# A change to a kernel

A Trainium2 kernel in raw Bass. Each change is traced through the code before it is run; then its result is given, and at the end why.

## The inputs

From the reference program:

~~~python
D_MODEL = 1024
BATCH = 1
SEQ = 512
DEPTH = 1
CTX_LEN = 256
GRID_W = 64
EPS = 1e-6
CHUNK = 128
A_GROUPS = 8
A_WIDTH = 1024
A_GROUP_DIM = A_WIDTH // A_GROUPS
N_HEADS = 16
N_KV_HEADS = 4
HEAD_DIM = 64
B_WIDTH = N_HEADS * HEAD_DIM
KV_WIDTH = N_KV_HEADS * HEAD_DIM
WINDOW = 128
BLOCK = 128
ROPE_BASE = 10000.0
N_EXPERTS = 16
CAPACITY_FACTOR = 2
D_EXPERT = 2048
OFF_U = 0
OFF_VA = OFF_U + A_WIDTH
OFF_Q = OFF_VA + A_WIDTH
OFF_K = OFF_Q + B_WIDTH
OFF_VB = OFF_K + KV_WIDTH
OFF_GATE = OFF_VB + KV_WIDTH
IN_COLS = OFF_GATE + 2 * D_MODEL
N_META = 16
N_DIR = 2
RWKV_HEADS = 8
RWKV_WIDTH = RWKV_HEADS * HEAD_DIM
DECAY_LORA = 64
ICL_LORA = 64
GATE_LORA = 160
LNX_EPS = 64e-5
ATTN_Q_HEADS = 8
ATTN_KV_HEADS = 2
ATTN_GROUP = ATTN_Q_HEADS // ATTN_KV_HEADS
ATTN_Q_WIDTH = ATTN_Q_HEADS * HEAD_DIM
ATTN_KV_WIDTH = ATTN_KV_HEADS * HEAD_DIM
Q_BLOCK = 128
ROPE_THETA = 10000.0
AXIS_DIM = HEAD_DIM // 2
AXIS_FREQS = AXIS_DIM // 2
D_FF = 4 * D_MODEL
NORM_EPS = 1e-6
def setup_inputs(seed=0):
    out = dict(first_inputs(seed))
    for name, value in second_inputs(seed + 1).items():
        if name != "x":
            out[name + "_2"] = value
    for name, value in third_inputs(seed + 2).items():
        if name != "x":
            out[name + "_3"] = value
    return out
def setup_inputs(seed=0):
    import zlib
    import numpy as np
    out = dict(_drawn_inputs(seed))
    spreads = {}
    factors = {'norm1_g': 2.829,
     'b_merge_gate': 8.0,
     'gmlp_ln_g': 4.497,
     'gmlp_ln_b': 8.0,
     'b_spatial': 8.0,
     'attn_sink': 64.0,
     'norm2_g': 3.139,
     'k_norm_g_2': 2.892,
     'pre_norm_3': 8.0,
     'post_norm_3': 8.0,
     'even_conv_b_3': 64.0,
     'ret_gn_3': 200.0,
     'q_a_norm_3': 8.0,
     'kv_a_norm_3': 8.0}
    for name, (base, spread) in spreads.items():
        noise = np.random.default_rng([zlib.crc32(name.encode()), seed]).standard_normal(out[name].shape)
        drawn = base * np.exp(spread * noise) if base else spread * noise
        out[name] = __import__('jax').numpy.asarray(drawn.astype(out[name].dtype))
    for name, factor in factors.items():
        out[name] = (out[name] * factor).astype(out[name].dtype)
    return out
~~~

## The kernel

This version passes the check below. Parts that the changes do not touch are left out, as marked.

~~~python
from contextlib import ExitStack, contextmanager
import numpy as np
import concourse.bass as bass
from concourse import mybir
ALU = mybir.AluOpType
ACT = mybir.ActivationFunctionType
AX = mybir.AxisListType
F32 = mybir.dt.float32
I32 = mybir.dt.int32
P = 128
D = 1024
KC = D // P
# ... lines 13 to 23 left out
NBLK = 9
# ... lines 25 to 54 left out
    before = np.where(a[None] >= a[:, None], 0, neg)
    after = np.where(a[None] <= a[:, None], 0, neg)
# ... lines 57 to 60 left out
    before = [p < f, p > f]
# ... lines 62 to 83 left out
def columns(parts):
    at, where = 0, {}
    for name, a in parts:
        where[name] = (at, at + a.shape[1])
        at += a.shape[1]
    return where, at
# ... lines 90 to 97 left out
        self.sem, self.base, self.sent = sem, 0, 0
    def add(self, by):
        self.sent += by
        return by
# ... lines 102 to 108 left out
        self.engine, self.count = engine, count
# ... lines 110 to 128 left out
        self.psum = ctx.enter_context(nc.psum_tensor("banks", [P, BANKS * 512], F32))
        self.bank = [self.psum[:, 512 * i:512 * i + 512] for i in range(BANKS)]
# ... lines 131 to 145 left out
        self.side = [{k: count(f"side{i}_{k}") for k in ("squared", "summed", "kept", "rooted", "inverse", "spread", "chunk", "shifted", "step")}
                     for i in range(6)]
# ... lines 148 to 165 left out
        self.tiles, self.named, self.issued, self.done = [], {}, 0, 0
# ... lines 167 to 175 left out
        at = self.pcols[name] + i
        return self.param[rows, at:at + 1]
    def use_params(self, which, at=0):
        first = at
# ... lines 180 to 209 left out
        self.slot, self.turn, self.before, last, turns = [], [], [], {}, [0] * slots
# ... lines 211 to 245 left out
class DenseStage:
    def __init__(self, core, jobs, banks=range(BANKS), before=(), lanes=(), loads=(), pool_too=False):
        self.pool_too, self.later = pool_too, 0
        self.core, self.banks, self.before, self.lanes, self.loads = core, list(banks), before, lanes, loads
        self.ready = {}
        self.emptied = {"act": core.read_act, "dve": core.read_dve}
        self.work, self.units, self.first = [], [], {}
        count, full, nb = {"act": 0, "dve": 0}, 0, len(self.banks)
        for name, groups_for in jobs:
            self.first[name] = len(self.units)
            for c0, cw, group in core.named[name]:
                todo = list(groups_for(c0, cw))
                gs = []
                for i, (m, nn, operands, by, evict, *post) in enumerate(todo):
# ... lines 260 to 262 left out
                    unit = dict(m=m, nn=nn, operands=operands, by=by, evict=evict, post=post[0] if post else None, nth=count[by],
                                used=group[-1][0] + 1 if last else None, full=full, bank=core.bank[self.banks[at % nb]],
                                old=self.units[at - nb] if at >= nb else None)
# ... lines 266 to 272 left out
    def after(self, name, i, other, j, by=1):
        self.ready[self.first[name] + i] = [lambda pe, k: self.wait_evicted(pe, other, j + by * k)]
    def wait_evicted(self, engine, name, i):
        unit = self.units[self.first[name] + i]
        sem = self.emptied[unit["by"]]
        engine.wait_ge(sem.sem, sem.at(unit["nth"]))
    def tensor(self, pe):
        core = self.core
        at = 0
        for group, gs in self.work:
            kcs = sum(kc for _, _, kc, _ in group)
            for n, kk0, kc, cw in group:
                core.weight_ready(pe, n)
                w = core.ring_tile(n)
                for i, u in enumerate(gs):
                    out = u["bank"][0:u["m"], 0:u["nn"]]
                    if kk0 == 0 and u["old"]:
                        freed = self.emptied[u["old"]["by"]]
                        pe.wait_ge(freed.sem, freed.at(u["old"]["nth"]))
# ... lines 292 to 305 left out
        core = self.core
# ... lines 307 to 334 left out
        core = self.core
# ... lines 336 to 388 left out
def units_of(x, tokens, read, by="act", post=None, first=0):
# ... lines 390 to 402 left out
class Norm(Side):
    def __init__(self, core, sems, x, kc, tokens, squares, out, gain, n, eps=1e-6, shift=None, square=None, post=None, banks=(0, 2, 6),
                 keep=None, root_at=32):
        self.parted = False
        self.core, self.s, self.x, self.kc, self.tokens, self.squares, self.out = core, core.side[sems], x, kc, tokens, squares, out
        self.gain, self.n, self.eps, self.shift, self.square, self.post = gain, n, eps, shift, square, post
        self.wide = min(4, kc) if kc != 3 else 2
        bank = lambda i: core.psum[:, 512 * i:]
        self.part, self.sums, self.spread = bank(banks[0])[:, 0:tokens], bank(banks[1]), bank(banks[2])[:, 0:tokens]
# ... lines 412 to 414 left out
        sem = self.s["shifted" if self.shift else "chunk"]
# ... lines 416 to 426 left out
        core, s, mm, tokens = self.core, self.s, self.core.nc.tensor.matmul, self.tokens
# ... lines 428 to 444 left out
        core, s, mm, tokens = self.core, self.s, self.core.nc.tensor.matmul, self.tokens
# ... lines 446 to 453 left out
        core, s, nc, tokens = self.core, self.s, self.core.nc, self.tokens
# ... lines 455 to 464 left out
        ins = root(core, self.root[:, 0:full], self.sums[:, 0:full], self.n, self.eps)
# ... lines 466 to 480 left out
        core, s, nc, tokens = self.core, self.s, self.core.nc, self.tokens
# ... lines 482 to 489 left out
        ins = nc.vector.reciprocal(self.root[:, 0:full], self.root[:, 0:full])
# ... lines 491 to 544 left out
class TwoNorms(Side):
    def __init__(self, core, sems, x, squares, gain_squared, gain, out, keeps, root, meta=None):
        self.core, self.s, self.x, self.squares, self.gain_squared, self.gain, self.out = core, core.side[sems], x, squares, gain_squared, gain, out
        self.keeps, self.meta = keeps, meta
        self.part, self.sums, self.second = core.bank[0:2], core.bank[2], core.bank[3]
        self.first, self.both, self.spread_meta = core.bank[5], core.bank[7], core.bank[6][:, SEQ - META:SEQ]
# ... lines 551 to 554 left out
        core, s, mm = self.core, self.s, self.core.nc.tensor.matmul
# ... lines 556 to 581 left out
        core, s, nc = self.core, self.s, self.core.nc
# ... lines 583 to 628 left out
class NormAgain(Side):
    def __init__(self, core, sems, x, root, gain, out):
        self.core, self.s, self.x, self.gain, self.out = core, core.side[sems], x, gain, out
# ... lines 632 to 636 left out
        core, s, mm, ident = self.core, self.s, self.core.nc.tensor.matmul, self.core.c("common", "ident")
# ... lines 638 to 649 left out
class HeadNorm(Side):
    def __init__(self, core, sems, x, chunks, tokens, squares, keep, sel, pick, per, n, eps, gain, out, banks, root, first=None,
                 after=None, scale=None, floor=None):
        self.after, self.scale, self.floor = after, scale, floor
        self.core, self.s, self.x, self.chunks, self.tokens, self.squares, self.keep = core, core.side[sems], x, chunks, tokens, squares, keep
        self.sel, self.pick, self.per, self.n, self.eps, self.gain, self.out, self.root = sel, pick, per, n, eps, gain, out, root
        self.groups = [range(c, min(c + 4, chunks)) for c in range(0, chunks, 4)]
        bank = lambda i: core.psum[:, 512 * i:]
        self.part, self.sums, self.spread = bank(banks[0])[:, 0:tokens], bank(banks[1]), [bank(b)[:, 0:tokens] for b in banks[2:]]
        self.first = first
        tiles = token_tiles(tokens)
        self.col = lambda t, c: (t * chunks + c) * per
    def pe(self, pe):
        core, s, mm, tokens, per = self.core, self.s, self.core.nc.tensor.matmul, self.tokens, self.per
        for i, cs in enumerate(self.groups):
# ... lines 665 to 696 left out
        core, s, nc, tokens = self.core, self.s, self.core.nc, self.tokens
        for i, cs in enumerate(self.groups):
# ... lines 699 to 711 left out
        ins = root(core, self.root[:, 0:self.col(full, 0)], self.sums[:, 0:self.col(full, 0)], self.n, self.eps)
# ... lines 713 to 719 left out
        core, s, nc, tokens = self.core, self.s, self.core.nc, self.tokens
# ... lines 721 to 733 left out
        for at in roots:
# ... lines 735 to 745 left out
class Centre(Side):
    def __init__(self, core, sems, x, chunks, tokens, sel, n, banks):
        self.core, self.s, self.x, self.chunks, self.tokens, self.sel, self.n = core, core.side[sems], x, chunks, tokens, sel, n
        self.sums = [core.psum[:, 512 * b:512 * b + tokens] for b in banks]
    def pe(self, pe):
        core, s = self.core, self.s
# ... lines 752 to 769 left out
class Rope(Side):
    def __init__(self, core, sems, x, chunks, tokens, rot, cos, sin, banks, tmp, first=None):
        self.core, self.s, self.x, self.chunks, self.tokens = core, core.side[sems], x, chunks, tokens
        self.rot, self.cos, self.sin, self.first, self.running = rot, cos, sin, first, {}
# ... lines 774 to 776 left out
        core, s = self.core, self.s
# ... lines 778 to 790 left out
        core, s, nc = self.core, self.s, self.core.nc
# ... lines 792 to 810 left out
        self.side, self.n = side, n
# ... lines 812 to 817 left out
class Exchange(Side):
    def __init__(self, core, sems, x, out, chunks, tokens, banks, first):
        self.core, self.s, self.x, self.out, self.chunks, self.tokens, self.first = core, core.side[sems], x, out, chunks, tokens, first
        self.swapped = [core.psum[:, 512 * b:512 * b + tokens] for b in banks]
    def pe(self, pe):
        core, s = self.core, self.s
        for c in range(self.chunks):
            self.first(pe, c)
            if c >= len(self.swapped):
                pe.wait_ge(s["chunk"].sem, s["chunk"].at(c - len(self.swapped) + 1))
# ... lines 828 to 835 left out
    def dve(self, dve):
        s = self.s
        for c in range(self.chunks):
            dve.wait_ge(s["spread"].sem, s["spread"].at(c + 1))
            self.core.nc.vector.tensor_copy(self.out[:, c, 0:self.tokens],
                                            self.swapped[c % len(self.swapped)]).then_inc(s["chunk"].sem, s["chunk"].add(1))
            yield
def token_groups(x, tokens, c, cw, read, by, c0=0):
# ... lines 844 to 847 left out
def copy_to(core, dst):
    def read(eng, ps, ch, t0, t1):
        to = dst[0:ps.shape[0], ch, t0:t1]
        if eng == "act":
            return core.nc.scalar.copy(to, ps)
        return core.nc.vector.tensor_copy(to, ps)
    return read
def root(core, out, sums, n, eps):
    return core.nc.scalar.activation(out, sums, ACT.Sqrt, scale=1.0 / n, bias=core.eps[eps][0:out.shape[0]])
# ... lines 857 to 866 left out
        self.tensor, self.at = tensor, at
# ... lines 868 to 870 left out
def attention(core, pairs, scale, rows, probs, dv, base=0, gate=None, rest=None):
    nc, ident = core.nc, core.c("common", "ident")
    n, width = len(pairs), rows[0].shape[1] // 2
    row = [[r[:, h * width:(h + 1) * width] for h in range(2)] for r in rows]
# ... lines 875 to 877 left out
        core.att[k] for k in ("s_ready", "s_read", "m_ready", "e_ready", "n_ready", "t_ready", "t_read", "o_ready", "o_read"))
# ... lines 879 to 882 left out
    with core.stage() as block:
        @block.tensor
        def _(pe):
# ... lines 886 to 927 left out
            def values(i):
# ... lines 929 to 933 left out
                def product(h, b):
                    v, kp = heads[h][4][b]
                    at = 512 * h + b * P if b < 4 else TAIL + P * h
                    to = out[64 * h:64 * h + 64, 0:m] if one_pass else out[:, P * h:P * h + m]
                    return nc.tensor.matmul(to, v, (probs if b < 4 else rest)[i % 2][0:kp, at:at + m], start=b == 0, stop=b == len(heads[h][4]) - 1)
# ... lines 939 to 1039 left out
        self.core, self.rows, self.bank, self.at, self.evicted, self.slots = core, rows, bank, at, evicted, slots
    def pe(self, pe):
        core, mm = self.core, self.core.nc.tensor.matmul
# ... lines 1043 to 1059 left out
        self.core, self.va, self.u, self.ws, self.bsB, self.mixed, self.consts, self.sums, self.square = core, va, u, ws, bsB, mixed, consts, sums, square
        self.banks, self.u_ready, self.va_ready = [core.bank[b] for b in banks], u_ready, va_ready
        self.mean, self.var = core.small[:, 24:28], core.small[:, 28:32]
    def pe(self, pe):
        core, m, mm = self.core, self.core.mix, self.core.nc.tensor.matmul
# ... lines 1065 to 1083 left out
        core, m, nc = self.core, self.core.mix, self.core.nc
# ... lines 1085 to 1104 left out
        core, m, nc = self.core, self.core.mix, self.core.nc
# ... lines 1106 to 1147 left out
        self.core, self.silu, self.kept, self.i = core, silu, kept, i
# ... lines 1149 to 1151 left out
        self.bank = banks[len(uses) % len(banks)]
# ... lines 1153 to 1156 left out
        core = self.core
# ... lines 1158 to 1168 left out
        core = self.core
# ... lines 1170 to 1183 left out
        tt, step = self.products.core.nc.vector.tensor_tensor, Chain(dve, self.count)
# ... lines 1185 to 1198 left out
def first_block(core):
    nc, dram = core.nc, core.dram
    X, H, S2, S3, S4, S5, S6 = [s[:, :].rearrange("p (k t) -> p k t", k=KC) for s in core.slab]
    x, h = X[:, :, META:], H[:, :, 0:SEQ]
    flat = [s[:, :] for s in core.slab]
# ... lines 1204 to 1226 left out
    core.weight_limit = core.expert_tile + SLOTS - 1
# ... lines 1228 to 1237 left out
            sp.dma_start(core.area[:, 0:width], dram["first"]).then_inc(at_tables.sem, 16)
# ... lines 1239 to 1408 left out
    both = lambda t, p: t[:, 2 * p:2 * p + 2, :]
# ... lines 1410 to 1455 left out
class RouterInputs(Side):
    def __init__(self, core, wr, gain, shift, gained, row, bank):
        self.core, self.s, self.wr, self.gain, self.shift, self.gained, self.row, self.bank = core, core.side[0], wr, gain, shift, gained, row, bank
    def pe(self, pe):
        pe.wait_ge(self.core.loaded.sem, self.core.loaded.at(16))
        for k in range(KC):
            last = self.core.nc.tensor.matmul(self.bank, self.shift[:, k:k + 1].broadcast_to([P, P]), self.wr[:, k, :], start=k == 0, stop=k == KC - 1)
        last.then_inc(self.s["summed"].sem, self.s["summed"].add(1))
        yield
    def dve(self, dve):
# ... lines 1466 to 1469 left out
        nc.vector.tensor_tensor(self.gained[:, :, 0:EXPERTS], self.wr, self.gain.unsqueeze(2).broadcast_to([P, KC, EXPERTS]), ALU.mult)
# ... lines 1471 to 1473 left out
class Router(Side):
    def __init__(self, core, x, squares, gained, row, outputs):
        self.core, self.x, self.squares, self.gained, self.row, self.outputs, self.s = core, x, squares, gained, row, outputs, core.side[1]
# ... lines 1477 to 1552 left out
    def dve(self, dve):
        core, nc, s = self.core, self.core.nc, self.s
        aff, r, tmax, left, by_expert = self.aff, self.r, self.tmax, self.left, self.by_expert
        by_token = lambda t: t.unsqueeze(2).broadcast_to([P, 4, EXPERTS])
# ... lines 1557 to 1561 left out
        step(nc.vector.tensor_tensor(aff, aff, self.row.unsqueeze(1).broadcast_to([P, 4, EXPERTS]), ALU.add))
        step(nc.vector.tensor_reduce(tmax[:, 0:4], aff, AX.X, ALU.max))
        nc.vector.tensor_tensor(aff, aff, by_token(tmax[:, 0:4]), ALU.subtract).then_inc(core.v2a.sem, core.v2a.add(1))
        dve.wait_ge(core.a2v.sem, core.a2v.at(1))
        step(nc.vector.tensor_reduce(tmax[:, 4:8], aff, AX.X, ALU.add))
# ... lines 1567 to 1579 left out
def experts(core, x, xtok, rank, aff, iota, gain, shift):
# ... lines 1581 to 1598 left out
    ahead_of = [(core.slab[0].rearrange("p (k t) -> p k t", k=KC)[:, :, 0:META], core.dram["meta"]),
                (core.use_params("p2", columns([(n, np.zeros((1, w))) for n, w in PARAMS["p1"]])[1]), core.dram["p2"]),
                (core.area[:, 0:columns(masks)[1]], core.dram["second"])]
# ... lines 1602 to 1605 left out
    with core.stage() as block:
# ... lines 1607 to 1740 left out
        def _(dve):
            def pick(i):
                mine = slice(2 * i, 2 * i + 2)
                by_expert = lambda t: t.rearrange("p t (e s) -> p t e s", e=2)
                all4 = lambda t: t[:, :, mine].unsqueeze(3).broadcast_to([P, 4, 2, CAP])
# ... lines 1746 to 1748 left out
                slots = iota.unsqueeze(1).unsqueeze(1).broadcast_to([P, 4, 2, CAP])
# ... lines 1750 to 1770 left out
            def add(i):
                for ch in range(KC):
                    dve.wait_ge(moe["comb_full"].sem, moe["comb_full"].at(KC * i + ch + 1))
                    if i >= 1:
                        dve.wait_ge(moe["added"].sem, moe["added"].at(KC * (i - 1) + ch + 1))
                    nc.vector.scalar_tensor_tensor(out=x[:, ch, :], in0=CB[ch % 2][:, :], scalar=core.mod[:, 40 + ch, 0:1], in1=x[:, ch, :],
                                                   op0=ALU.mult, op1=ALU.add).then_inc(moe["added"].sem, moe["added"].add(1))
# ... lines 1778 to 1842 left out
class Gates(Side):
    def __init__(self, core, sems, z, weights, g, tokens, shifted):
        self.core, self.s, self.z, self.weights, self.g, self.tokens, self.shifted = core, core.side[sems], z, weights, g, tokens, shifted
        self.units = [(c, a, b) for c in range(4) for a, b in splits_of(tokens)]
    def pe(self, pe):
# ... lines 1848 to 1850 left out
        for i, (c, a, b) in enumerate(self.units):
# ... lines 1852 to 1857 left out
    def act(self, act):
# ... lines 1859 to 1864 left out
        for i, (c, a, b) in enumerate(self.units):
# ... lines 1866 to 1868 left out
    def dve(self, dve):
        for _ in range(len(self.units) + 1):
            yield
def second_block(core):
    nc, dram = core.nc, core.dram
    X, H, S2, S3, S4, S5, S6 = [s.rearrange("p (k t) -> p k t", k=KC) for s in core.slab]
# ... lines 1875 to 1896 left out
    norms = TwoNorms(core, 0, X[:, :, META:], S6[:, :, 0:SEQ], gains[:, 0:8], gains[:, 8:16], H[:, :, META:],
                     [core.rstd[:, 0:SEQ], core.slab[4][:, 0:SEQ]], small[:, 32:48],
                     (X[:, :, 0:META], H[:, :, 0:META], meta_gain, core.work[:, 2 * RW:2 * RW + KC * META].rearrange("p (k t) -> p k t", k=KC)))
# ... lines 1900 to 1928 left out
    goes_on = core.area[:, columns(second_constants())[1]:][:, 0:WIDE]
# ... lines 1930 to 1979 left out
    again = NormAgain(core, 0, X, small[:, 32:48], lambda k: core.col("mix_g", k), H)
# ... lines 1981 to 1995 left out
    def outputs_first(side, last, n):
        pe_steps = side.pe
# ... lines 1998 to 2000 left out
        side.pe = steps
# ... lines 2002 to 2043 left out
    added = lambda dve, p: nc.vector.tensor_tensor(pair_of(X, 2 * p), raw[p % 2], pair_of(X, 2 * p), ALU.add)
    SevenStage(core, [SevenProducts(core, "wo2", lambda k, a, b: ga[:, 4 * k:4 * k + 4, a:b], T, core.slab[5], Carve(core.slab[6]), lambda p: raw[p % 2],
                                    added, "dve", behind=lambda act, p: nc.scalar.activation(pair_of(S3, 2 * p), pair_of(X, 2 * p), ACT.Square))]).run()
# ... lines 2047 to 2056 left out
    loads = [(p3, dram["p3"]), (core.area[:, 0:columns(consts)[1]], dram["third"]), (where.bitcast(I32), dram["positions"].partition_broadcast(P))]
    normed = Norm(core, 0, X, KC, T, S3, H, lambda c: core.col("ffn_g", c), D)
    flat = Carve(spare[:, :, :].rearrange("p k c -> p (k c)"))
    normed_h = core.side[0]["chunk"]
# ... lines 2061 to 2063 left out
    down = DeepProducts(core, "ff2", hidden, T, X, S6, H, ring4, core.rstd[:, 0:T // 2], Carve(core.work), up)
    SevenStage(core, [up, down], before=[normed], loads=loads, lanes=[(10, [Angles(core, 1, where, core.work[:, SEQ:2 * SEQ], len(loads))])]).run()
class SevenStage(DenseStage):
    def __init__(self, core, parts, before=(), lanes=(), loads=(), banks=range(BANKS), pool_too=False):
        self.core, self.parts, self.before, self.lanes, self.loads, self.pool_too = core, parts, before, lanes, loads, pool_too
        self.units = range(sum(4 * part.count for part in parts)) if pool_too else ()
# ... lines 2070 to 2080 left out
class SevenProducts:
# ... lines 2082 to 2123 left out
    def follow(self, done, uses, banks):
# ... lines 2125 to 2135 left out
        totals.update(product=7 * new - finals, sums=0 if self.sums_of else 1, plain=4 * self.plain, plain_read=4 * self.plain, rows=self.count if self.post else 0,
# ... lines 2137 to 2144 left out
    def product_done(self, engine, p, which):
# ... lines 2146 to 2148 left out
        else:
            before = sum(7 - pair[2] for pair in self.pairs[self.plain:p])
            self.after(engine, "product", before + self.ORDER.index(which) + 1)
# ... lines 2152 to 2163 left out
    def product(self, bank, a, b):
        mm, h = self.core.nc.tensor.matmul, self.h
        if self.rows:
            for t in range(2):
                for k in range(h):
                    last = mm(bank[:, t, :], b[:, k, t * P:(t + 1) * P], a[:, k, :], start=k == 0, stop=k == h - 1)
            return last
        for k in range(h):
            last = mm(bank, a[:, k, :], b[:, k, :], start=k == 0, stop=k == h - 1)
        return last
    def pe(self, pe, before):
# ... lines 2175 to 2196 left out
        for p in range(self.plain, self.count):
# ... lines 2198 to 2203 left out
            for at, which in enumerate(self.ORDER):
# ... lines 2205 to 2209 left out
                last = self.product(self.bank[p, which], a, b)
                if which == 3 and final:
                    last.then_inc(core.weight_used.sem, 1)
                else:
                    self.done(last, "product")
# ... lines 2215 to 2341 left out
class DeepProducts:
# ... lines 2343 to 2365 left out
    def product_done(self, engine, i, which):
        if which == 3:
            engine.wait_ge(self.core.weight_used.sem, self.tiles[i][2] + 1)
        else:
            s = self.core.deep["product"]
# ... lines 2371 to 2375 left out
    def pe(self, pe, before):
# ... lines 2377 to 2379 left out
        for i, (q, t, tile, A) in enumerate(self.tiles):
# ... lines 2381 to 2384 left out
            for at, which in enumerate(self.order(i)):
# ... lines 2386 to 2388 left out
                if q and t == 0:
                    after("read", 7 * (q - 1) + self.order(1).index(which) + 1)
# ... lines 2391 to 2400 left out
                else:
                    last.then_inc(s["product"].sem, s["product"].add(1))
                yield
    def act(self, act):
# ... lines 2405 to 2409 left out
        for q in range(4):
            act.wait_ge(s["read"].sem, s["read"].at(7 * q + 7))
            nc.scalar.activation(self.squares[:, 2 * q:2 * q + 2, :], self.out[:, 2 * q:2 * q + 2, :], ACT.Square)
    def dve(self, dve):
# ... lines 2414 to 2442 left out
        for i, (q, t, tile, A) in enumerate(self.tiles):
            X = lambda a, b: self.out[:, 2 * q + a, self.halves[b][0]:self.halves[b][1]]
# ... lines 2445 to 2447 left out
            for at, which in enumerate(self.order(i)):
# ... lines 2449 to 2461 left out
                if t:
                    if which == 4:
                        done(add(X(1, 0), P_(4)), "read")
                    if which == 1:
                        done(nc.vector.tensor_copy(s1, P_(1)), "read")
                        dve.wait_ge(s["read"].sem, s["read"].at(7 * q + 2))
                        add(X(0, 0), s1)
                    if which == 6:
                        done(tt(u2, P_(6), s1, ALU.add), "read")
                        dve.wait_ge(s["read"].sem, s["read"].at(7 * q + 3))
                        add(X(0, 1), u2)
                    if which == 7:
                        done(tt(u3, P_(7), u2, ALU.add), "read")
                        dve.wait_ge(s["read"].sem, s["read"].at(7 * q + 4))
                        add(X(1, 0), u3)
                        add(X(1, 1), u3)
                    if which == 2:
                        done(add(X(0, 0), P_(2)), "read")
                    if which == 5:
                        step(add(X(0, 1), P_(5)))
                        done(add(X(1, 1), P_(5)), "read")
                    if which == 3:
                        done(add(X(0, 1), P_(3)), "read")
# ... lines 2485 to 2500 left out
class RwkvStream:
    def __init__(self, core, i, square, early, late):
        self.AB = core.psum[:, 1024 * i:1024 * i + 1024].rearrange("p (b c) -> p b c", b=2)
        self.flat = core.psum[:, 1024 * i:1024 * i + 1024]
        self.to_act, self.to_dve, self.act_read, self.dve_read, self.dve_step, self.scaled, self.masked = core.tile[i]
        units = lambda t: t.rearrange("p (u t) -> p u t", u=4)
        take = Carve(square)
        self.both = take(512)
        self.DT, self.D = units(self.both[:, 0:256]), units(self.both[:, 256:512])
        self.X, self.M, self.NT, self.raw = (units(take(256)) for _ in range(4))
        self.AU = units(take(512))
        take = Carve(early)
        self.AUin, self.VT = units(take(512)), take(P)
# ... lines 2514 to 2519 stand in the diff
        m = {name: homes[name](size) for name, size in sizes.items()}
        self.AR, self.BK = (m[n].rearrange("p (d j t) -> p d j t", d=2, j=2) for n in ("AR", "BK"))
        self.G, self.Hs = (m[n].rearrange("p (d b c) -> p d b c", d=2, c=64) for n in ("G", "H"))
        self.Rhat, self.Vp = m["Rhat"].rearrange("p (d t) -> p d t", d=2), m["Vp"]
        self.PC = m["PC"].rearrange("p (d b) -> p d b", d=2)
# ... lines 2525 to 2533 left out
LEVELS = (2, 4, 8, 16, 32)
TO_ACT, TO_DVE, ACT_READ, DVE_READ = len(LEVELS) + 2, len(LEVELS) + 2, len(LEVELS) + 2, len(LEVELS) + 3
# ... lines 2536 to 2567 left out
class Factors(Side):
# ... lines 2569 to 2646 left out
    def dve(self, dve):
# ... lines 2648 to 2651 left out
        both_dirs = lambda t: t.unsqueeze(1).broadcast_to([P, 2, T])
# ... lines 2653 to 2703 left out
def recurrence(core, pieces, streams, factors, ahead):
    nc, ident, eye64 = core.nc, core.c("common", "ident"), core.c("common", "eye64")
    head = core.c("common", "head")
    T, L, LAST = TOK2, len(LEVELS), NBLK - 1
    halves = splits_of(T)
    masks = lambda n: core.c("second", n).rearrange("p (d t) -> p d t", d=2)
    strict, upto = masks("strict"), masks("upto")
    level = {b: masks(f"level{b}") for b in (1, 2, 4, 8, 16, 32)}
    half = [slice(0, 64), slice(64, P)]
    home = lambda u, c: half[c]
    away = lambda u, c: half[1 - c] if u else half[c]
# ... lines 2715 to 2720 stand in the diff
            if c0 <= c < c0 + n:
                return pieces[p], slice(t0 + LB * (c - c0), t0 + LB * (c - c0) + LB)
    scan_bank = core.bank[6]
    r = core.rwkv
    plan = RwkvPlan(len(pieces), len(streams))
    pre_at, scan_at = [], []
# ... lines 2727 to 2745 left out
    with core.stage() as block:
# ... lines 2747 to 2752 left out
        def _(pe):
# ... lines 2754 to 2773 left out
            def tiles(st, start, jobs):
                yield from idle_until(0, start)
                for i, parts in enumerate(jobs):
                    W, cs = P, range(2)
                    act_read = lambda n: pe.wait_ge(st.act_read.sem, st.act_read.at(ACT_READ * i + n))
                    dve_read = lambda n: pe.wait_ge(st.dve_read.sem, st.dve_read.at(DVE_READ * i + n))
                    def products(pairs_of, target=lambda u, c: half[c]):
                        for j, lhsT, rhs in pairs_of:
                            for d in range(2):
                                for c in cs:
                                    for h in range(2):
                                        w, tok = tokens_of(parts, c)
                                        side = {"a": w.AR[half[h], d, 0, tok], "r": w.AR[half[h], d, 1, tok],
                                                "b": w.BK[half[h], d, 0, tok], "k": w.BK[half[h], d, 1, tok]}
# ... lines 2788 to 2806 stand in the diff
                    if i >= 1:
                        act_read(0)
                        dve_read(0)
                    products(((1, "a", "b"), (0, "b", "a"), (2, "k", "a")))
                    last = products(((3, "b", "a"),), away)
                    last.then_inc(st.to_act.sem, st.to_act.add(1))
# ... lines 2813 to 2817 left out
                        p, t0, _, _ = parts[0]
                        nc.tensor.transpose(st.flat[:, 2 * P:3 * P], pieces[p].Vp[:, t0:t0 + P], ident)
                    else:
                        for p, t0, _, c in parts:
                            mm(st.flat[half[c], 2 * P:3 * P], pieces[p].Vp[:, t0:t0 + LB], ident, start=True, stop=True)
                    for d, (a, b), to in ((0, (0, 64), home), (0, (64, P), lambda u, c: away(2, c)), (1, (0, P), lambda u, c: away(1, c))):
# ... lines 2824 to 2837 stand in the diff
                            dve_read(2 + l)
                            pe.wait_ge(st.masked.sem, st.masked.at((L - 1) * i + l + 1))
                            if l == 0:
                                for u in range(4):
                                    for c in cs:
                                        mm(st.flat[away(u, c), 448 + P * u:512 + P * u], st.NT[half[c], u, :], st.VT[half[c], half[u // 2]],
                                           start=True, stop=True)
                            if l in (1, 2):
# ... lines 2846 to 2852 stand in the diff
                    yield
                    act_read(L + 1)
                    products(((0, "b", "r"), (1, "k", "r"))).then_inc(st.to_dve.sem, st.to_dve.add(1))
                    yield
                    dve_read(L + 2)
                    for k in range(12):
                        for c in cs:
# ... lines 2860 to 2876 left out
        def _(act):
# ... lines 2878 to 2880 left out
            def tiles(st, start, jobs):
                yield from idle_until(0, start)
                for i, parts in enumerate(jobs):
                    W, cs = P, range(2)
                    full = lambda n: act.wait_ge(st.to_act.sem, st.to_act.at(TO_ACT * i + n))
                    read = lambda ins: ins.then_inc(st.act_read.sem, st.act_read.add(1))
# ... lines 2887 to 2889 left out
                    nc.scalar.copy(st.X, crossed[:, :, 0:64])
                    nc.scalar.copy(by_unit(st.AUin)[:, :, :, 0:64], st.flat[:, 0:256].rearrange("p (d h c) -> p h d c", d=2, h=2))
                    read(nc.scalar.copy(st.VT, st.flat[:, 256:384]))
                    yield
                    for l in range(1, L):
                        yield
                        full(2 + l)
                        ins = nc.scalar.copy(st.X, crossed[:, :, 0:64])
# ... lines 2898 to 2901 left out
                        read(ins)
                        yield
                    yield
                    full(L + 2)
                    read(nc.scalar.copy(st.AU, crossed))
# ... lines 2907 to 2919 left out
                    read(ins)
# ... lines 2921 to 2923 left out
        def _(pool):
# ... lines 2925 to 2928 left out
            def tiles(st, start, jobs):
                yield from idle_until(0, start)
                for i, parts in enumerate(jobs):
                    W = P
# ... lines 2933 to 2935 left out
                    if i >= 1:
                        pool.wait_ge(st.to_act.sem, st.to_act.at(TO_ACT * (i - 1) + 5))
                    for p, t0, n, c in parts:
                        w, b = pieces[p], t0 // LB
                        for d in range(2):
                            ins = tt(st.BKc[:, :, d, LB * c:LB * (c + n)].rearrange("p j (b l) -> p j b l", l=LB),
                                     w.BK[:, d, :, t0:t0 + LB * n].rearrange("p j (b l) -> p j b l", l=LB),
                                     w.PC[:, d, b:b + n].unsqueeze(1).unsqueeze(3).broadcast_to([P, 2, n, LB]), ALU.mult)
                    ins.then_inc(st.scaled.sem, st.scaled.add(1))
                    yield
                    for l in range(L - 1):
                        pool.wait_ge(st.to_act.sem, st.to_act.at(TO_ACT * i + 2 + l))
                        tt(by_unit(st.M)[0:W], by_unit(st.raw)[0:W], of(level[LEVELS[l + 1]], W),
# ... lines 2949 to 2955 left out
        def _(dve):
# ... lines 2957 to 2968 left out
            def tiles(st, start, jobs):
                yield from idle_until(0, start)
                for i, parts in enumerate(jobs):
                    W, cs = P, range(2)
                    full = lambda k: dve.wait_ge(st.to_dve.sem, st.to_dve.at(TO_DVE * i + k))
                    x_done = lambda k: dve.wait_ge(st.to_act.sem, st.to_act.at(TO_ACT * i + k))
                    read = lambda ins: ins.then_inc(st.dve_read.sem, st.dve_read.add(1))
                    product = lambda j: st.AB[0:W, :, j * P:(j + 1) * P].rearrange("p h (d t) -> p h d t", d=2)
                    tile_step = Chain(dve, st.dve_step)
                    if i >= 1:
# ... lines 2979 to 2985 stand in the diff
                    tt(by_unit(st.M)[0:W], product(0), of(level[2], W), ALU.mult)
                    nc.vector.tensor_copy(by_unit(st.raw)[0:W], product(0))
                    read(tt(by_unit(st.NT)[0:W], product(2), of(strict, W), ALU.mult))
                    yield
# ... lines 2990 to 2997 stand in the diff
                    tt(by_unit(st.RB)[0:W], product(0), of(upto, W), ALU.mult)
                    read(tt(by_unit(st.RK)[0:W], product(1), of(upto, W), ALU.mult))
                    yield
                    full(L + 2)
                    for p, t0, n, c0 in parts:
                        w = pieces[p]
# ... lines 3004 to 3011 left out
                    read(ins)
# ... lines 3013 to 3046 left out
class Angles(Side):
    def __init__(self, core, sems, where, ang, loads):
        self.core, self.s, self.where, self.ang, self.loads = core, core.side[sems], where, ang, loads
# ... lines 3050 to 3090 left out
def third_block(core, out):
# ... lines 3092 to 3139 left out
    gated = core.side[5]["step"]
# ... lines 3141 to 3164 left out
    def added(y, squares, i):
        return Norm(core, 0, y, KC, SEQ, squares, y, lambda k: core.col("post", KC * i + k), D,
                    post=lambda k: nc.vector.tensor_tensor(x[:, k, :], x[:, k, :], y[:, k, :], ALU.add))
# ... lines 3168 to 3176 left out
    normed_h = core.side[1]["chunk"]
# ... lines 3178 to 3182 left out
    for side, c0 in ((latents[0], 0), (latents[1], 3)):
        side.x_ready = lambda act, k, c0=c0: latent.pair_done(act, (c0 + k) // 2)
# ... lines 3185 to 3238 left out
class Retention(Side):
# ... lines 3240 to 3303 left out
    def dve(self, dve):
        core, r, nc = self.core, self.core.ret, self.core.nc
        by4 = lambda t: t.rearrange("p (m i) -> p m i", m=4)
        for n in range(4):
            dve.wait_ge(r["keys_turned"].sem, r["keys_turned"].at(n + 1))
            nc.vector.tensor_tensor(self.kz.rearrange("p (h c) -> p h c", h=8), self.kv.rearrange("p (h c) -> p h c", h=8),
                                    self.zeta.unsqueeze(2).broadcast_to([P, 8, 64]), ALU.mult).then_inc(r["keys_read"].sem, r["keys_read"].add(1))
# ... lines 3311 to 3373 left out
def laid_out(inputs):
# ... lines 3375 to 3378 left out
    arrays = {
# ... lines 3380 to 3383 left out
        "p1": np.ascontiguousarray(np.concatenate([
            chunks(c2), chunks(x["b_ada"]), chunks(x["norm1_g"]), chunks(x["b_merge_gate"]), chunks(x["norm2_g"]),
            chunks(x["final_g"]), np.broadcast_to(x["attn_sink"], (P, 16)), chunks(x["gmlp_ln_g"]), chunks(x["gmlp_ln_b"])], 1)),
# ... lines 3387 to 3400 left out
~~~

## The check

Each version is built for the chip and then run in the instruction-level simulator with its race detector on. The run must end, and the outputs must be finite and agree with the reference within bounds. A version can fail by a data race, a semaphore race, a deadlock, NaN or inf, wrong values, a read of memory that it has not written, or a refusal by the build. The simulator fills memory that was never written with NaN and refuses most reads of bytes that still belong to an earlier tile.

## Change 1, to the kernel above

~~~diff
--- before.py
+++ after.py
@@ -2514,6 +2514,11 @@
         self.BT, self.KT = (take(256).rearrange("p (d c) -> p d c", d=2) for _ in range(2))
         self.BKc = late.rearrange("p (j d t) -> p j d t", j=2, d=2)
         self.RB, self.RK = self.D, self.X
+        self.changes = self.flat[:, 352:608].rearrange("p (q e c) -> p q e c", e=2, c=32)
+    def changed(self, unit, b):
+        return self.changes[:, unit // 2, 1 - unit % 2].rearrange("p (n b) -> p n b", b=b)
+    def columns(self, units, b, e):
+        return self.both[:, 0:64 * units].rearrange("p (q e n s b) -> p q e n s b", e=2, n=32 // b, s=2, b=b)[:, :, e, :, 1 - e, :]
 class RwkvSlot:
     def __init__(self, homes):
         sizes = {"AR": 4 * WIDE, "BK": 4 * WIDE, "G": 2 * NBLK * 64, "H": 2 * NBLK * 64, "Rhat": 2 * WIDE, "Vp": WIDE, "PC": 2 * NBLK}
@@ -2715,6 +2720,7 @@
     by_unit = lambda t: t.rearrange("p (h d) t -> p h d t", h=2)
     of = lambda mask, W: mask[0:W].unsqueeze(1).broadcast_to([W, 2, 2, 64])
     blocks = lambda t: t.rearrange("p (b l) -> p b l", l=LB)
+    side_of = lambda t, b, side: t.rearrange("p (n e b) -> p n e b", e=2, b=b)[:, :, side, :]
     last_piece = lambda parts: max(p for p, _, _, _ in parts)
     def tokens_of(parts, c):
         for p, t0, n, c0 in parts:
@@ -2788,19 +2794,21 @@
                                         last = mm(st.AB[target(2 * h + d, c), h, j * P + d * 64:j * P + d * 64 + 64], side[lhsT], side[rhs],
                                                   start=True, stop=True)
                         return last
-                    def crossing(first, every, n, lhsT, rhs, source, target):
+                    def crossing(first, every, n, lhsT, rhs, source, target, swapped=0):
                         for u in (1, 0, 2, 3):
                             for c in cs:
-                                last = mm(st.flat[target(u, c), first + every * u:first + every * u + n], lhsT[source(u, c), u, :], rhs[source(u, c), u, :],
-                                          start=True, stop=True)
+                                last = mm(st.flat[target(u, c), first + every * u:first + every * u + n], lhsT[source(u, c), u, :],
+                                          rhs[source(u, c), u ^ swapped, :], start=True, stop=True)
                         return last
-                    def both_updates():
-                        for ud, ut in ((1, 0), (2, 1), (3, 2), (0, 3)):
-                            for c in cs:
-                                mm(st.flat[home(ud, c), 448 + 64 * ud:512 + 64 * ud], st.DT[away(ud, c), ud, :], st.X[away(ud, c), ud, :], start=True, stop=True)
-                            for c in cs:
-                                last = mm(st.flat[away(ut, c), 192 + 64 * ut:256 + 64 * ut], st.X[away(ut, c), ut, :], st.DT[away(ut, c), ut, :],
-                                          start=True, stop=True)
+                    def update_of_D(u, b):
+                        for c in cs:
+                            last = mm(st.changed(4 + (u ^ 1), b)[home(u, c)], st.DT[away(u, c), u, :], side_of(st.X[away(u, c), u, :], b, u % 2),
+                                      start=True, stop=True)
+                        return last
+                    def update_of_DT(u, b):
+                        for c in cs:
+                            last = mm(st.changed(u, b)[away(u, c)], st.X[away(u, c), u, :], side_of(st.DT[away(u, c), u, :], b, 1 - u % 2),
+                                      start=True, stop=True)
                         return last
                     if last_piece(parts):
                         pe.wait_ge(r["ready"].sem, r["ready"].at(last_piece(parts)))
@@ -2824,14 +2832,18 @@
                         for c in cs:
                             w, tok = tokens_of(parts, c)
                             mm(st.flat[to(0, c), d * P + a:d * P + b], w.AR[:, d, 0, tok], ident[:, a:b], start=True, stop=True)
-                    crossing(384, P, 64, st.M, st.D, home, away).then_inc(st.to_act.sem, st.to_act.add(1))
+                    crossing(384, P, 64, st.M, st.D, home, away, swapped=1).then_inc(st.to_act.sem, st.to_act.add(1))
                     yield
                     for l in range(L):
                         act_read(1 + l)
+                        b = LEVELS[l]
                         if l < L - 1:
-                            last = both_updates()
+                            for ud, ut in ((1, 0), (2, 1), (3, 2), (0, 3)):
+                                update_of_D(ud, b)
+                                last = update_of_DT(ut, b)
                         else:
-                            last = crossing(192, 64, 64, st.X, st.DT, away, away)
+                            for u in (1, 0, 2, 3):
+                                last = update_of_DT(u, b)
                         last.then_inc(st.to_dve.sem, st.to_dve.add(1))
                         yield
                         if l < L - 1:
@@ -2846,7 +2858,7 @@
                                 pe.wait_ge(st.scaled.sem, st.scaled.at(i + 1))
                                 for d in range(2):
                                     nc.tensor.transpose(st.flat[:, P * d:P * d + P], st.BKc[:, l - 1, d, :], ident)
-                            crossing(384, P, 64, st.M, st.D, home, away).then_inc(st.to_act.sem, st.to_act.add(1))
+                            crossing(384, P, 64, st.M, st.D, home, away, swapped=1).then_inc(st.to_act.sem, st.to_act.add(1))
                             yield
                     dve_read(L + 1)
                     crossing(384, P, P, st.DT, st.AUin, away, home).then_inc(st.to_act.sem, st.to_act.add(1))
@@ -2979,7 +2991,7 @@
                         dve.wait_ge(st.act_read.sem, st.act_read.at(ACT_READ * i))
                     x_done(1)
                     for d in range(2):
-                        tt(by_unit(st.D)[0:W, :, d, :], product(1)[:, :, d, :], level[1][0:W, 1 - d].unsqueeze(1).broadcast_to([W, 2, 64]), ALU.mult)
+                        tt(by_unit(st.D)[0:W, :, 1 - d, :], product(1)[:, :, d, :], level[1][0:W, 1 - d].unsqueeze(1).broadcast_to([W, 2, 64]), ALU.mult)
                     tile_step(tt(by_unit(st.DT)[0:W], product(3), of(level[1], W), ALU.mult))
                     tt(st.both[0:W].rearrange("p (u t) -> p u t", u=8), st.both[0:W].rearrange("p (u t) -> p u t", u=8),
                        eye64[0:W].unsqueeze(1).broadcast_to([W, 8, 64]), ALU.add)
@@ -2990,8 +3002,11 @@
                     yield
                     for l in range(L):
                         full(1 + l)
-                        n = 512 if l < L - 1 else 256
-                        read(tt(st.both[:, 0:n], st.both[:, 0:n], st.flat[:, 192:192 + n], ALU.add))
+                        b, n = LEVELS[l], 8 if l < L - 1 else 4
+                        for e in range(2):
+                            old = st.columns(n, b, e)
+                            ins = tt(old, old, st.changes[:, 0:n // 2, 1 - e].rearrange("p q (n b) -> p q n b", b=b), ALU.add)
+                        read(ins)
                         yield
                         yield
                     full(L + 1)
~~~

### Trace

1. The diff, hunk by hunk.
- `RwkvStream`: `changes`, a view of `flat` columns 352:608 as [P, q=4, e=2, 32]. Also `changed(unit, b)` (one 32-column slot) and `columns(units, b, e)` (a view of `both`).
- `recurrence`: helper `side_of`.
- PE: `crossing` gains `swapped`. `both_updates` becomes `update_of_D` and `update_of_DT`, each 32 columns wide.
- PE, before the levels: M-by-D crossing with `swapped=1`.
- PE, level loop: `b = LEVELS[l]`. The last level uses four `update_of_DT` calls instead of a crossing at 192.
- PE, in-loop crossing: `swapped=1`.
- DVE, start of tile: D of direction d goes to unit slot `1 - d`.
- DVE, level loop: one add over 512 or 256 columns becomes two strided adds with one increment.

2. Which columns does each slot own? `changed(unit)` starts at 352 + 64·(unit//2) + 32·(1 − unit%2). For DT units 0..3 this gives 384, 352, 448, 416. For logical D unit u the slot is `4 + (u ^ 1)`: 480, 512, 544, 576. With 512 columns per bank, 480:512 ends exactly at the boundary and 512:544 begins bank 1, so no matmul output straddles a bank.

3. Does the new footprint touch anything that the old waits did not protect? The old updates wrote 192:448 (DT) and 448:704 (D). The new ones write 352:608, a subset. The VT product at `448 + P * u` and the crossings at `384 + P * u` overlap both versions. Updates still follow `act_read(1 + l)`, and crossings still follow `dve_read(2 + l)`. No wait was removed.

4. Are the counts intact? ACT's first `read` follows the VT copy, giving 1, then one for each l = 1..4, giving 2..5. PE waits for 1 + l = 1..5. DVE increments once at NT, then once per level, giving 2..6, then `dve_read(L + 2)` = 7 after RK. Two adds with one increment keep this count. Level 0 waits `full(1)`, a middle level l=2 waits `full(3)`, and the last `full(5)`, each matched by one `last.then_inc` on `to_dve`.

5. Does the second add's increment cover the first add? The Trainium skill's PSUM page says VectorE's queue is strict FIFO. A later Vector op's completion on that queue therefore stands behind the earlier one. The two adds write disjoint columns, so neither reads the other's result. At the next level the data is read only after `full(2 + l)`, which PE sends after a crossing gated by `dve_read(2 + l)`; this closes the same-engine read-after-write through a semaphore.

6. Could matmuls of different row tiles now meet in one bank and quadrant? Bank 0 receives DT for all u (rows `away(u, c)`, output `away(u, c)`) and D for u=0 (rows `away(0, c)` = half[c], output half[c]). In bank 0, row half equals output half throughout. Bank 1 receives D for u = 1..3: rows half[1−c], output half[c], always opposite. Old D units at 448, 512, 576, 640 had the same division. M-by-D crossings also fit: u=0 at 384 goes home to home, and the others in bank 1 go from half[c] to half[1−c]. The offset 352 preserves the pairing.

7. Is D read from where it is now stored? DVE writes logical d at `1 - d` with mask `level[1][0:W, 1 - d]` and source `product(1)[:, :, d, :]`. Thus logical u lies at u ^ 1. Crossing reads `rhs[source(u, c), u ^ swapped, :]`, with rows home(u, c) = half[c] whatever u is. `update_of_D` takes its left operand from DT, not D, and writes slot 4 + (u ^ 1). The eye addition treats all eight units alike. The final `crossing(384, P, P, st.DT, st.AUin, away, home)` keeps swapped = 0. RB aliases D but is rewritten through `by_unit` after `full(L + 1)`, in straight order.

8. Do the adds pair the right halves? `columns(..., b, e)` selects physical unit parity e and block side 1 − e; the operand is slot 1 − e. DT unit u of parity e: slot 1 − e, contents side `1 - u % 2` = 1 − e. D physical parity e is logical parity 1 − e: contents side `u % 2` = 1 − e, slot 1 − (u^1)%2 = 1 − e. Both agree.

9. Are the omitted columns truly zero? For d=0, products 0 and 3 have b as lhsT and a as rhs, so p is the b token and f the a token; a printed line gives `before = [p < f, p > f]`. DT and M are then upper and D lower. M holds only the off-diagonal block of size b (`level[2]` first, then `level[LEVELS[l + 1]]`), and D is block diagonal at b. X = MᵀD has columns only on even blocks, so D·X changes side 0 = u%2. Xᵀ·DT changes odd blocks, side 1 = 1 − u%2. Direction 1 mirrors this. The construction of the level masks is left out; the printed uses agree with this reading.

10. Shapes. At b=2, `side_of` gives [64, 16, 2] and `changed` gives [64, 16, 2]. At b=8, [64, 4, 8]. At b=32, [64, 1, 32]. Adds with n=8: [128, 4, 32//b, b] on both sides, three free dimensions; with n=4: [128, 2, 1, 32]. The Pool multiply already printed uses a [P, 2, n, LB] broadcast, also three free dimensions. Only one tensor input is in PSUM, and the fp32 output is in SBUF.

11. Is any slot read unwritten? Levels 0..3 write all eight slots, DT on away rows and D on home rows, with c=0,1 covering 128 partitions. The last level writes four DT slots and DVE reads `0:n // 2` = 2 q, exactly those. Every update and crossing matmul is start and stop, so cleared written-bits lose no open sum among them.

12. Name reuse: PE's `b` is set after the `(a, b)` loop, and `last` is returned by both helpers. DVE's `n` is rebound in `for p, t0, n, c0`. Lines 3004 to 3011 are left out, so a use of `b` there cannot be checked.

13. The forecast is a pass. The riskiest new access is the strided in-place add of PSUM slots into half of each unit. `columns` with `1 - e`, matched by `side_of` in the two update helpers, closes it. The residual doubt is the unseen mask definition and unseen uses of D.

Verdict before the run: it passes the check (chance of passing: 88 in 100).

### Result

The version passed the check. It also gave the right result on a Trainium2 chip.

## Why change 1 passed

A near version failed with a data race:

~~~text
PsumBankConflict: PSUM bank conflict (core 0): PE WRITE(banks) and the earlier PE WRITE(banks) both use PSUM bank 0, partitions 0-31, and nothing orders them: the earlier instruction is PE instruction #4514 and engine PE is only synchronized with PE instructions through #4480. PSUM collision: two Tensor Engine matmuls from different row tiles (stationary operands at SBUF partitions 64 and 0, tiling mode 64x64) write the same PSUM bank quadrant (partitions 0-63 and 0-63) without ordering. The PE array runs different row tiles of one tiling mode concurrently; on trn2 this is NRT error 1004 (PSUM_COLLISION) at 4 or more fp32 columns per matmul and silently wrong sums at 1-2 columns.
[cut]
~~~

From that version to this one:

~~~diff
--- before.py
+++ after.py
@@ -2515,6 +2515,7 @@
         self.BKc = late.rearrange("p (j d t) -> p j d t", j=2, d=2)
         self.RB, self.RK = self.D, self.X
+        self.changes = self.flat[:, 352:608].rearrange("p (q e c) -> p q e c", e=2, c=32)
     def changed(self, unit, b):
-        return self.flat[:, 192 + 32 * unit:224 + 32 * unit].rearrange("p (n b) -> p n b", b=b)
+        return self.changes[:, unit // 2, 1 - unit % 2].rearrange("p (n b) -> p n b", b=b)
     def columns(self, units, b, e):
         return self.both[:, 0:64 * units].rearrange("p (q e n s b) -> p q e n s b", e=2, n=32 // b, s=2, b=b)[:, :, e, :, 1 - e, :]
@@ -3003,8 +3004,7 @@
                         full(1 + l)
                         b, n = LEVELS[l], 8 if l < L - 1 else 4
-                        change = st.flat[:, 192:192 + 32 * n].rearrange("p (q e n b) -> p q e n b", e=2, n=32 // b, b=b)
                         for e in range(2):
                             old = st.columns(n, b, e)
-                            ins = tt(old, old, change[:, :, e], ALU.add)
+                            ins = tt(old, old, st.changes[:, 0:n // 2, 1 - e].rearrange("p q (n b) -> p q n b", b=b), ALU.add)
                         read(ins)
                         yield
~~~

The easiest place to break was which PSUM bank each update lands in. `update_of_DT` has its stationary rows and its output in the same half, `away(u, c)`. `update_of_D` does too for u=0, but for u=1..3 its rows are `half[1-c]` and its output `half[c]`.

The near version placed slots at `192 + 32 * unit`. Its D updates for u=0..3 then began at 352, 320, 416 and 384, all in bank 0 beside the DT slots at 192..288. Rows from 64 and rows from 0 therefore both wrote partitions 0-63 of bank 0 with nothing ordering them. The message reports this for bank 0: stationary operands "at SBUF partitions 64 and 0". The pair is likely a D update of u=1..3 and a same-half write; the message does not name them.

Here `self.changes = self.flat[:, 352:608]` with `1 - unit % 2` puts DT at 384, 352, 448, 416 and D at 480, 512, 544, 576. Only u=0's D stays in bank 0; the crossing-half ones begin at 512, in bank 1. The DVE add reads the same view with `1 - e`, so writer and reader agree.

The deciding rule, that different row tiles of one tiling mode must not write one bank and quadrant unordered, comes from the message and the Trainium skill's PSUM page. The near version on a chip: not run.

The trace in hindsight. The forecast was right. Step 6 decided it: it separated rows from output halves in each bank and found D for u=1..3 in bank 1, with D for u=0 and all DT in bank 0. Step 2's starts, 384, 352, 448, 416 and 480, 512, 544, 576, recount correctly, as do step 4's counts to 7. Step 13 called the strided add the riskiest access, whereas the near version's run points at the placement of step 6. Step 9 rested on left-out masks, and step 12 left open uses of `b` in left-out lines; the correct simulator and chip results settle both for this version.

To carry over. When matmul outputs are narrowed or repacked in PSUM, recompute each output's 512-column bank and list the stationary row half against the output half of every unordered matmul there; different row tiles of one tiling mode must not write one bank and quadrant unordered.
